# A change to a kernel

A Trainium2 kernel in Tile for eight cores. Each change is traced through the code before it is run; then its result is given, and at the end why.

## The inputs

From the reference program:

~~~python
D_MODEL = 1024
BATCH = 1
SEQ = 1024
DEPTH = 2
GRID_W = 64
CTX_LEN = 256
ATTN_HEADS = 4
ATTN_HEAD_DIM = 64
ATTN_V_DIM = 2 * ATTN_HEAD_DIM
ATTN_WIDTH = ATTN_HEADS * ATTN_V_DIM
QK_WIDTH = ATTN_HEADS * 2 * ATTN_HEAD_DIM
POOL_WINDOWS = (2, 4, 8, 16)
POOL_WIDTH = D_MODEL // 4
POOL_GROUP = POOL_WIDTH // len(POOL_WINDOWS)
CONV_WIDTH = D_MODEL // 4
CONV_KERNEL = 31
CONV_PAD = CONV_KERNEL // 2
MIX_WIDTH = ATTN_WIDTH + POOL_WIDTH + CONV_WIDTH
IN_WIDTH = 2 * QK_WIDTH + ATTN_WIDTH + POOL_WIDTH + 2 * CONV_WIDTH
SPLITS = (QK_WIDTH, 2 * QK_WIDTH, 2 * QK_WIDTH + ATTN_WIDTH,
          2 * QK_WIDTH + ATTN_WIDTH + POOL_WIDTH,
          2 * QK_WIDTH + ATTN_WIDTH + POOL_WIDTH + CONV_WIDTH)
FFN_HIDDEN = ((8 * D_MODEL + 3 * 256 - 1) // (3 * 256)) * 256
ROPE_THETA = 10000.0
EPS = 1e-6
BLOCK_Q = 128
kernel_name = "hybrid_diffattn_pool_conformer_dit"
~~~

The reference program's inputs, by name, type and shape, before any split over the cores:

~~~text
x: bfloat16 [1, 1024, 1024]
c: bfloat16 [1, 1024]
ctx: bfloat16 [1, 256, 1024]
c_ctx: bfloat16 [1024]
w_mod: bfloat16 [2, 1024, 6144]
b_mod: bfloat16 [2, 6144]
norm1_g: bfloat16 [2, 1024]
w_in: bfloat16 [2, 1024, 2304]
q_norm_g: bfloat16 [2, 64]
k_norm_g: bfloat16 [2, 64]
lambda_q1: bfloat16 [2, 64]
lambda_k1: bfloat16 [2, 64]
lambda_q2: bfloat16 [2, 64]
lambda_k2: bfloat16 [2, 64]
subln_g: bfloat16 [2, 128]
pool_w: bfloat16 [2, 4, 64, 64]
pool_scale: bfloat16 [2, 256]
conv_dw_w: bfloat16 [2, 31, 256]
conv_dw_b: bfloat16 [2, 256]
conv_ln_g: bfloat16 [2, 256]
conv_ln_b: bfloat16 [2, 256]
w_out: bfloat16 [2, 1024, 1024]
norm2_g: bfloat16 [2, 1024]
w_ffn_in: bfloat16 [2, 1024, 5632]
w_ffn_out: bfloat16 [2, 2816, 1024]
~~~

## The kernel

This version passes the check below. Parts that the changes do not touch are left out, as marked.

~~~python
import math
import numpy as np
import concourse.bass as bass
from concourse import mybir
F32 = mybir.dt.float32
F16 = mybir.dt.float16
BF = mybir.dt.bfloat16
ACT = mybir.ActivationFunctionType
OP = mybir.AluOpType
AX = mybir.AxisListType
ALL8 = ("core_a", "core_b", "hbm")
GROUPS = [list(range(8))]
NT = 160
# ... lines 14 to 20 stand in the diff
        "ctx": (None, ALL8, None),
        "w_mod": (None, None, ALL8),
        "b_mod": (None, ALL8),
    }
def _tables():
# ... lines 26 to 36 left out
    S = sin[:, pair].T * sign[:, None]
    tab = np.zeros((8, 128, 640), np.float32)
    wins = [[2, 4], [8, 16]]
    for r in range(8):
# ... lines 41 to 43 left out
        for ch in range(2):
            for hf in range(2):
                w = wins[ch][hf]
                for (off, n, L) in ((8, 128, 1024), (152, 32, 256)):
                    tt = r * n + np.arange(n)
                    lo = np.clip(tt - w // 2, 0, L)
# ... lines 50 to 53 left out
def kernel(tc, ins, outs):
    nc = tc.nc
    V, S, G, T = nc.vector, nc.scalar, nc.gpsimd, nc.tensor
# ... lines 57 to 60 left out
    with ExitStack() as es:
        K = es.enter_context(tc.sbuf_pool(name="const", bufs=1))
        W = es.enter_context(tc.sbuf_pool(name="wst", bufs=NRING))
        A = es.enter_context(tc.sbuf_pool(name="act", bufs=1))
        R2 = es.enter_context(tc.sbuf_pool(name="rot", bufs=2))
# ... lines 66 to 73 stand in the diff
                              reason="load behind the send's source")
        crow = K.tile([16, 128], BF, name="crow")
        nc.sync.dma_start(out=crow[0:8, :], in_=ins["c"][0, :].rearrange("(a b) -> a b", b=128))
        nc.sync.dma_start(out=crow[8:16, :], in_=ins["c_ctx"][:].rearrange("(a b) -> a b", b=128))
        eye32 = K.tile([128, 128], F32, name="eye32")
        nc.sync.dma_start(out=eye32[:], in_=eye_d[:, :])
        xrow = A.tile([128, 1024], BF, name="xrow", tag="xr", bufs=2)
# ... lines 81 to 84 left out
        def load_wmod(l):
            src = ins["w_mod"][l].rearrange("(c p) n -> p c n", p=128)
            wmod[l] = []
            for i in range(2):
                t = W.tile([128, 4096], BF, name="ws", tag="ws")
                v = t[:, 0:3072].rearrange("p (a b) -> p a b", b=768)
                for q in range(2):
                    nc.sync.dma_start(out=v[:, 2 * q:2 * q + 2, :], in_=src[:, 4 * i + 2 * q:4 * i + 2 * q + 2, :])
                wmod[l].append(v)
        rowE = K.tile([32, 128], BF, name="rowE")
        rowC = K.tile([124, 128], BF, name="rowC")
        rowD = K.tile([34, 128], BF, name="rowD")
        S.dma_start(out=rowE[0:12, :], in_=ins["b_mod"].rearrange("l (a b) -> (l a) b", b=128))
# ... lines 98 to 103 stand in the diff
        tab = K.tile([128, 640], F32, name="tab_sb")
        lamr = K.tile([128, 2, 4, 64], BF, name="lamr")
# ... lines 106 to 112 stand in the diff
                o += r
            for i, nm in enumerate(("lambda_q1", "lambda_k1", "lambda_q2", "lambda_k2")):
                nc.sync.dma_start(out=lamr[:, :, i, :], in_=ins[nm][:, :].unsqueeze(0).to_broadcast([128, 2, 64]))
            for l in range(2):
                for h in range(2):
                    nc.sync.dma_start(out=pw[h * 64:(h + 1) * 64, l, :, h * 64:(h + 1) * 64],
                                      in_=ins["pool_w"][l].rearrange("(c h) d e -> h d c e", h=2)[h])
        S.preload_act_table_set("natural_log_exp_and_others")
        epsc = K.tile([128, 1], F32, name="epsc")
# ... lines 122 to 124 left out
        def rsq(o, i, bias):
            S.activation(out=o, in_=i, func=ACT.Ln, bias=bias)
            S.activation(out=o, in_=o, func=ACT.Exp, scale=-0.5)
        def sigm(o, i):
            V.tensor_scalar(out=o, in0=i, scalar1=-1.0, scalar2=43.0, op0=OP.mult, op1=OP.min)
            S.activation(out=o, in_=o, func=ACT.Exp)
            S.activation(out=o, in_=o, func=ACT.Ln, bias=onec[:o.shape[0], 0:1])
            S.activation(out=o, in_=o, func=ACT.Exp, scale=-1.0)
        slabs = {}
        def slab(l, key, parts, shape, gate=None):
            t = W.tile([128, 4096], BF, name="ws", tag="ws")
            n = 1
            for d in shape:
                n *= d
            v = t[:, 0:n].rearrange("p (a b) -> p a b", b=shape[1])
            for (sl, s) in parts:
                d = nc.sync.dma_start(out=v[sl] if sl is not None else v, in_=s)
                if gate is not None:
# ... lines 143 to 151 stand in the diff
            win_slab(l, "v", 1024, 512)
            win_slab(l, "ab", 1792, 512)
            win_slab(l, "up", 1536, 256)
        def load_wout(l, gate):
            src = ins["w_out"][l].rearrange("(c p) n -> p c n", p=128)
            for j in range(2):
                slab(l, ("wo", j), [((ALLP, slice(4 * i, 4 * i + 4), ALLP), src[:, 4 * i:4 * i + 4, j * 512:(j + 1) * 512])
                                    for i in range(2)], [8, 512], gate)
        def load_ffn_in(l, js, gate):
            w = ins["w_ffn_in"][l].rearrange("(c p) n -> p c n", p=128)
            for j in js:
                slab(l, ("fi", j), [((ALLP, ALLP, slice(0, 256)), w[:, :, j * 256:(j + 1) * 256]),
                                    ((ALLP, ALLP, slice(256, 512)), w[:, :, 2816 + j * 256:2816 + (j + 1) * 256])], [8, 512], gate)
        def load_ffn_out(l):
            w = ins["w_ffn_out"][l].rearrange("(c p) n -> p c n", p=128)
            if l == 0:
                for j in range(6):
                    n = min(4, 22 - 4 * j)
                    slab(l, ("fo", j), [((ALLP, slice(2 * i, 2 * i + 2), ALLP), w[:, 4 * j + 2 * i:4 * j + 2 * i + 2, :])
                                        for i in range(n // 2)], [n, 1024])
            else:
                for mp in range(4):
                    for hf in range(2):
                        slab(l, ("fo", mp, hf), [(None, w[:, 11 * hf:11 * hf + 11, mp * 256:(mp + 1) * 256])], [11, 256])
        eyeb = K.tile([128, 128], BF, name="eyeb")
        eyeh = K.tile([128, 128], F16, name="eyeh")
        V.tensor_copy(out=eyeb[:], in_=eye32[:])
        ones = {}
        for n in (1024, 256, 128):
            ones[n] = K.tile([128, 128], BF, name=f"ones{n}")
            V.memset(ones[n][:], 1.0 / n)
        ones256h = K.tile([128, 128], F16, name="ones256h")
# ... lines 184 to 191 left out
        V.tensor_copy(out=c32[:], in_=pc[:, 0:16])
# ... lines 193 to 195 left out
        V.tensor_tensor(out=csl[:], in0=cth[:], in1=c32[:], op=OP.mult)
        cs = K.tile([128, 8, 4], F16, name="cs")
        V.tensor_copy(out=cs[:, :, 0:2], in_=csl[:].rearrange("p (d c) -> p c d", d=2))
        V.tensor_tensor(out=cs[:, :, 2:4], in0=csl[:].rearrange("p (d c) -> p c d", d=2), in1=cs[:, :, 0:2], op=OP.subtract)
        V.tensor_copy(out=eyeh[:], in_=eye32[:])
        mod = [K.tile([128, 8, 12], F32, name=f"mod{l}") for l in range(2)]
        modmine = [K.tile([128, 6, 2], F32, name=f"modmine{l}") for l in range(2)]
        def buffers(l):
# ... lines 204 to 211 left out
            d["hs"] = A.tile([128, hf], F16, name=f"hs{l}", tag="hs", bufs=1)
            d["hr"] = A.tile([128, 10, hf], F16, name=f"hr{l}", tag="hr", bufs=1)
# ... lines 214 to 216 left out
        bufs = [buffers(0)]
# ... lines 218 to 223 left out
        def send(dst, src, **kw):
            s = cc.sems[sem_i[0]]
            sem_i[0] += 1
            inc = cc.remote_dma_broadcast_einops(dst, src, remote_sem=s, **kw)
# ... lines 228 to 234 left out
        V.tensor_copy(out=parE[:], in_=ppe[:, 0:32])
        def mods_partial(l):
            pm = psg()
            for j in range(6):
                for c in range(8):
                    T.matmul(pm[:, j * 4:(j + 1) * 4], lhsT=wmod[l][c // 4][:, c % 4, j * 128:(j + 1) * 128], rhs=cs[:, c, :],
                             start=(c == 0), stop=(c == 7))
            pmv = pm[:, 0:24].rearrange("p (j q) -> p j q", q=4)
# ... lines 243 to 254 stand in the diff
        win_slab(0, "up", 1536, 256)
        load_wmod(1)
        xT = A.tile([128, 8, NT], F32, name="xT")
        for half in range(2):
            px = psS()
            pxb = px[:].bitcast(BF)
# ... lines 261 to 267 left out
        class Norm:
            def __init__(self, l, which, n, hl):
                self.l, self.which, self.n, self.hl = l, which, n, hl
                self.sq = A.tile([128, 8, NT], BF, name="xsq", tag="xsq", bufs=1)
# ... lines 272 to 277 left out
            def finish(self, gcol):
                l, which, n, hl = self.l, self.which, self.n, self.hl
                rstd = A.tile([128, NT], F32, name="rstd", tag="rstd", bufs=2)
                rsq(rstd[:, 0:n], self.pm[:, 0:n], epsc[:, 0:1])
                xn = A.tile([128, 8, NT], F32, name="xn", tag="xn", bufs=1)
                h = A.tile([128, 8, NT], F16, name="h", tag="h", bufs=1)
                lo = A.tile([128, 8, NT], F16, name="hlo", tag="hlo", bufs=1) if hl else None
                Am = A.tile([128, 8, 2], F32, name="Am", tag="Am", bufs=2)
# ... lines 286 to 318 left out
        h, hlo = norm.finish(parE[:, 12:20])
        swap = [i ^ 1 for i in range(32)]
        ropeT = []
        def rope_tables(l):
            gsw = K.tile([128, 2], F32, name=f"gsw{l}")
            gq = parE[:, 28 + l:32:2]
            V.stream_shuffle(out=gsw[:], in_=gq, mask=swap)
            rt = K.tile([128, 4, 128], F32, name=f"rope{l}")
            eng = V if l == 0 else G
            for i in (1, 0):
                eng.tensor_scalar(out=rt[:, 2 * i, :], in0=tab[:, 0:128], scalar1=parE[:, 28 + l + 2 * i:29 + l + 2 * i], scalar2=None, op0=OP.mult)
                eng.tensor_scalar(out=rt[:, 2 * i + 1, :], in0=tab[:, 128:256], scalar1=gsw[:, i:i + 1], scalar2=None, op0=OP.mult)
# ... lines 331 to 354 stand in the diff
        lams = K.tile([128, 4], F32, name="lams")
        V.tensor_reduce(out=lams[:], in_=lamp[:], axis=AX.X, op=OP.add)
        lame = K.tile([128, 4], F32, name="lame")
        S.activation(out=lame[:], in_=lams[:], func=ACT.Exp)
        lamc = []
# ... lines 360 to 377 left out
        def qk(l, key, isk, h, lo, n, ps, write):
            w = slabs[(l, key)]
            parts = [h] if lo is None else [h, lo]
            for b in range(2):
                for hh in range(2):
# ... lines 383 to 385 left out
                    for c in range(8):
                        for src in parts:
                            T.matmul(ps[:, b * 512 + hh * NT:b * 512 + hh * NT + n], lhsT=w[:, c, m * 128:(m + 1) * 128],
                                     rhs=src[:, c, 0:n], start=(i == 0), stop=(i == nmm - 1))
                            i += 1
                pv = ps[:, b * 512:b * 512 + 2 * NT].rearrange("p (h t) -> p h t", t=NT)
                sq = R2.tile([128, 2, NT], F16, name="qsq")
                S.activation(out=sq[:, :, 0:n], in_=pv[:, :, 0:n], func=ACT.Square, scale=1.0 / 16)
# ... lines 394 to 411 stand in the diff
            nhl = 2 if full else 1
            streams = [(15, 128, 8, 128), (173, 32, 152, 32)][:2 if full else 1]
            conds = [(0, 0, NX), (1, NX, NT)] if full else [(0, 0, NX)]
            B = bufs[l]
            ks5 = B["ks"][:].rearrange("p (h u) (l t) -> p h u l t", u=2, l=nhl)
# ... lines 417 to 440 stand in the diff
                    t1v = t1[:, hh, :].rearrange("p (u t) -> p u t", u=2)
                    rx = rstd[:, hh, 0:NX].rearrange("p (u t) -> p u t", u=2)
# ... lines 443 to 450 stand in the diff
                        for (d0, d1, s0, s1) in ((0, 64, 0, NX), (64, 80, NX, NT)):
                            yv = y[:, hh, s0:s1].rearrange("p (u t) -> p u t", u=2)
                            S.copy(out=qs5[:, hd, :, 0, d0:d1], in_=yv)
                            last_q[0] = V.tensor_tensor(out=qs5[:, hd, :, 1, d0:d1], in0=yv, in1=qs5[:, hd, :, 0, d0:d1], op=OP.subtract)
            sA, sB = psS(), psS()
            qk(l, "k", 1, h, hlo, NT, sA, wr_k)
            send(B["kr"][:], B["ks"][:], **A2A)
# ... lines 458 to 461 left out
            pv = sA[:, 1024:1536]
# ... lines 463 to 465 left out
            S.copy(out=vs5[:, :, 0, 0:128], in_=pvh)
            V.tensor_copy(out=vs5[:, :, 1, 0:128], in_=pvh)
            pvc = psg()
            for m in range(4):
                for c in range(8):
                    T.matmul(pvc[:, m * 32:(m + 1) * 32], lhsT=wv[:, c, m * 128:(m + 1) * 128], rhs=h[:, c, NX:NT],
                             start=(c == 0), stop=(c == 7))
# ... lines 473 to 481 stand in the diff
            pa, pb = sB[:, 1024:1536], psg()
            for (ps, off) in ((pb, 256), (pa, 0)):
                for m in range(2):
                    for c in range(8):
                        T.matmul(ps[:, m * NT:m * NT + n], lhsT=wab[:, c, off + m * 128:off + (m + 1) * 128], rhs=h[:, c, 0:n],
                                 start=(c == 0), stop=(c == 7))
            pav = pa[:, 0:2 * NT].rearrange("p (m t) -> p m t", t=NT)
# ... lines 489 to 497 stand in the diff
                for c in range(8):
                    T.matmul(pu[:, m * NT:m * NT + n], lhsT=wup[:, c, m * 128:(m + 1) * 128], rhs=h[:, c, 0:n],
                             start=(c == 0), stop=(c == 7))
            puv = pu[:, 0:2 * NT].rearrange("p (m t) -> p m t", t=NT)
            S.copy(out=P[:, :, 8:136], in_=puv[:, :, 0:NX])
            if full:
                S.copy(out=P[:, :, 152:184], in_=puv[:, :, NX:NT])
            nst = len(streams)
            def cvw(ap, s):
                return ap[:, s * 60:(s + 1) * 60].rearrange("p (c t) -> p c t", t=30)
            def plw(ap, s):
                return ap[:, nst * 60 + s * 32:nst * 60 + (s + 1) * 32].rearrange("p (c t) -> p c t", t=16)
            for s, (eo, en, po, pn) in enumerate(streams):
                ch, phv = cvw(B["hs"], s), plw(B["hs"], s)
                G.tensor_copy(out=ch[:, :, 0:15], in_=E[:, :, eo:eo + 15])
                G.tensor_copy(out=ch[:, :, 15:30], in_=E[:, :, eo + en - 15:eo + en])
# ... lines 514 to 520 stand in the diff
            prods = [(0, 0), (1, 0), (0, 1)] if full else [(0, 0)]
            qx = A.tile([128, 5, 2, 128], F16, name="qx", tag="qx", bufs=1)
            for b in range(4):
                qv = qr[:, 2 * b:2 * b + 2, :].rearrange("p s (l t) -> p l s t", l=nhl)
                for li in range(nhl):
                    V.tensor_copy(out=qx[:, b, li, :].rearrange("p (s t) -> p s t", s=2), in_=qv[:, li, :, 0:64])
            if full:
                qv = qr[:].rearrange("p s (l t) -> p l s t", l=nhl)
                for li in range(nhl):
                    G.tensor_copy(out=qx[:, 4, li, :].rearrange("p (s t) -> p s t", s=8), in_=qv[:, li, :, 64:80])
            vctx = A.tile([128, 2, 128], F16, name="vctx", tag="vctx", bufs=1)
# ... lines 532 to 564 stand in the diff
                for b in range(c0 // 128, c1 // 128):
                    i1 = rstd[:, b * 128 - c0:(b + 1) * 128 - c0]
                    i0 = o32[:, b * 128:(b + 1) * 128]
                    if b < 4:
                        dst, ns = B["os"][:, 2 * b:2 * b + 2, 0:64], 2
                    else:
# ... lines 571 to 591 stand in the diff
                                rhs = kv[c * 64:(c + 1) * 64, 4 * blk_i:4 * blk_i + 4, ki, 0:NX]
                                o = so[c][:, blk_i * 512:(blk_i + 1) * 512].rearrange("p (r t) -> p r t", t=128)
                            else:
# ... lines 595 to 607 stand in the diff
                        T.matmul(pa_[:, k * 128:(k + 1) * 128], lhsT=p1[:, kt * 128:(kt + 1) * 128], rhs=d1[:], start=False, stop=True)
# ... lines 609 to 615 stand in the diff
                    else:
# ... lines 617 to 693 stand in the diff
                V.tensor_copy(out=mix[:, 0:4, 0:NX].rearrange("p h (u t) -> p h u t", u=2), in_=orv[:, :, :, 0:64])
                V.tensor_copy(out=mix[:, 0:4, NX:NT].rearrange("p h (u t) -> p h u t", u=2), in_=orv[:, :, :, 64:80])
            def mixc(c):
                if c < 4 and not full:
                    return B["or"][:, 2 * c:2 * c + 2, :].rearrange("p u t -> p (u t)")
                return mix[:, c, 0:n]
# ... lines 700 to 717 left out
            for ms in BANKS:
                for m in ms:
                    for c in (0, 1, 2, 3):
                        mm = T.matmul(accm(m), lhsT=slabs[(l, ("wo", m // 4))][:, c, (m % 4) * 128:(m % 4 + 1) * 128], rhs=mixc(c),
# ... lines 722 to 725 left out
            if l == 0:
                bufs.append(buffers(1))
                b1 = bufs[1]
                cc = cc_es.enter_context(tc.collective(
                    replica_groups=GROUPS, sems=5,
                    shared_outs=[b1["kr"][:], b1["qr"][:], b1["vr"][:], b1["or"][:], b1["hr"][:, 1:9, :]]))
            else:
                fin = A.tile([128, 8, 128], BF, name="fin", tag="xr", bufs=2)
                orow = A.tile([128, 1024], BF, name="orow", tag="xr", bufs=2)
# ... lines 735 to 741 stand in the diff
                    pg, pu_ = psg(), psg()
                else:
                    s_ = psS()
                    pg, pu_ = s_[:, 0:512], s_[:, 512:1024]
# ... lines 746 to 752 left out
                tg = R2.tile([128, 2, NT], F32, name="tg", tag="tg")
                last_tanh = S.activation(out=tg[:, :, 0:n], in_=gv, func=ACT.Tanh, scale=0.5)
                V.scalar_tensor_tensor(out=tg[:, :, 0:n], in0=tg[:, :, 0:n], scalar=1.0, in1=gv, op0=OP.add, op1=OP.mult)
                V.tensor_tensor(out=f[:, 2 * j:2 * j + 2, 0:n], in0=tg[:, :, 0:n], in1=uv, op=OP.mult)
# ... lines 757 to 763 stand in the diff
                load_in(1)
                acc = psS()
                for c in range(16):
                    for m in range(8):
                        T.matmul(accm(m), lhsT=slabs[(l, ("fo", c // 4))][:, c % 4, m * 128:(m + 1) * 128], rhs=f[:, c, 0:n],
                                 start=(c == 0 and m % 3 == 0), stop=False)
                norm = Norm(1, 0, NT, False)
                for ms in BANKS:
                    for m in ms:
                        for c in range(16, 22):
                            mm = T.matmul(accm(m), lhsT=slabs[(l, ("fo", c // 4))][:, c % 4, m * 128:(m + 1) * 128], rhs=f[:, c, 0:n],
                                          start=False, stop=(c == 21 and m == ms[-1]))
                    residual(g2h, ms, mm, norm)
                h, hlo = norm.finish(parE[:, 20:28])
# ... lines 778 to 794 left out
~~~

## The check

Each version is built for the chip and then run in the instruction-level simulator with its race detector on. The run must end, and the outputs must be finite and agree with the reference within bounds. A version can fail by a data race, a semaphore race, a deadlock, NaN or inf, wrong values, a read of memory that it has not written, or a refusal by the build. The simulator fills memory that was never written with NaN and refuses most reads of bytes that still belong to an earlier tile. Tile gives a tile its slot at its first write; tiles of one tag take their slots in the order in which the code first writes them, while other ready work may be reordered; a deadlock over slots is found when the kernel is built.

## Change 1, to the kernel above

~~~diff
--- before.py
+++ after.py
@@ -14,7 +14,7 @@
 NX = 128
 NC_ = 32
 EPS = 1e-6
-NRING = 8
+NRING = 11
 def input_shard_spec():
     return {
         "x": (None, ALL8, None),
@@ -66,8 +66,12 @@
         PS = es.enter_context(tc.psum_pool(name="ps", bufs=2))
         def psS():
             return PS.tile([128, 1536], F32, name="S", tag="S", bufs=2)
-        def psg(dt=F32):
-            return PS.tile([128, 512 if dt == F32 else 1024], dt, name="g", tag="g", bufs=2)
+        flip = [0]
+        def psg(dt=F32, tag=None):
+            if tag is None:
+                tag = "gx"[flip[0] % 2]
+                flip[0] += 1
+            return PS.tile([128, 512 if dt == F32 else 1024], dt, name=tag, tag=tag, bufs=1)
         def after(ins, on):
             tc.add_manual_dep(ins.ins, on.ins.name,
                               mybir.DependencyInfo(mybir.DependencyClass.Sync, mybir.DependencyReason.DATA),
@@ -98,6 +102,7 @@
         S.dma_start(out=rowE[12:28, :], in_=ins["norm1_g"].rearrange("l (a b) -> (l a) b", b=128))
         S.dma_start(out=rowE[28:30, :].rearrange("p (u d) -> p u d", u=2), in_=ins["q_norm_g"][:, :].unsqueeze(1).to_broadcast([2, 2, 64]))
         S.dma_start(out=rowE[30:32, :].rearrange("p (u d) -> p u d", u=2), in_=ins["k_norm_g"][:, :].unsqueeze(1).to_broadcast([2, 2, 64]))
+        S.dma_start(out=rowC[:], in_=ins["conv_dw_w"].rearrange("l k (a b) -> (l k a) b", b=128))
         load_wmod(0)
         pid_s = nc.sync.partition_id()
         pid_v = nc.vector.partition_id()
@@ -106,7 +111,6 @@
         pw = K.tile([128, 2, 2, 128], BF, name="pw")
         V.memset(pw[:], 0.0)
         def small_loads():
-            nc.sync.dma_start(out=rowC[:], in_=ins["conv_dw_w"].rearrange("l k (a b) -> (l k a) b", b=128))
             o = 0
             for nm, r in (("norm2_g", 16), ("pool_scale", 4), ("conv_dw_b", 4), ("conv_ln_g", 4), ("conv_ln_b", 4), ("subln_g", 2)):
                 nc.sync.dma_start(out=rowD[o:o + r, :], in_=ins[nm].rearrange("l (a b) -> (l a) b", b=128))
@@ -143,9 +147,9 @@
                     after(d, gate)
             slabs[(l, key)] = v
         ALLP = slice(None)
-        def win_slab(l, key, n0, n):
+        def win_slab(l, key, n0, n, gate=None):
             src = ins["w_in"][l].rearrange("(c p) n -> p c n", p=128)
-            slab(l, key, [((ALLP, slice(4 * i, 4 * i + 4), ALLP), src[:, 4 * i:4 * i + 4, n0:n0 + n]) for i in range(2)], [8, n])
+            slab(l, key, [((ALLP, slice(4 * i, 4 * i + 4), ALLP), src[:, 4 * i:4 * i + 4, n0:n0 + n]) for i in range(2)], [8, n], gate)
         def load_in(l):
             win_slab(l, "k", 512, 512)
             win_slab(l, "q", 0, 512)
@@ -243,12 +247,31 @@
             mm = modmine[l]
             lo = K.tile([128, 6, 2], F32, name=f"modlo{l}")
             V.tensor_tensor(out=lo[:], in0=pmv[:, :, 2:4], in1=parE[:, 6 * l:6 * l + 6].unsqueeze(2).to_broadcast([128, 6, 2]), op=OP.add)
-            V.tensor_tensor(out=mm[:], in0=pmv[:, :, 0:2], in1=lo[:], op=OP.add)
+            last = V.tensor_tensor(out=mm[:], in0=pmv[:, :, 0:2], in1=lo[:], op=OP.add)
+            mm_ins = last
             send(mod[l][:], mm[:].rearrange("p a b -> p (a b)"), **REP)
-        mods_partial(0)
+            return mm_ins
         win_slab(0, "k", 512, 512)
         nc.sync.dma_start(out=tab[:], in_=tab_d[bass.ds(pid_s, 1), :, :].rearrange("o p f -> (o p) f"))
-        win_slab(0, "q", 0, 512)
+        parC = K.tile([128, 124], F32, name="parC")
+        ppc = psg(BF)
+        T.transpose(ppc[:, 0:124], rowC[:], eyeb[0:124, 0:124])
+        V.tensor_copy(out=parC[:], in_=ppc[:, 0:124])
+        diag = [None, None]
+        def build_diag(l, eng, a, b, step):
+            if diag[l] is None:
+                diag[l] = A.tile([128, 62, 128], BF, name="diag", tag="big", bufs=1)
+            for j in range(a, b, step):
+                n = min(step, b - j)
+                eng.tensor_tensor(out=diag[l][:, j:j + n, :], in0=eyeb[:].unsqueeze(1).to_broadcast([128, n, 128]),
+                                  in1=parC[:, 62 * l + j:62 * l + j + n].unsqueeze(2).to_broadcast([128, n, 128]), op=OP.mult)
+        build_diag(0, V, 0, 28, 4)
+        mm0 = mods_partial(0)
+        wps = psg()
+        for i in range(9):
+            w_ = T.matmul(wps[:], lhsT=eyeb[:], rhs=xrow[:, 0:512], start=True, stop=True)
+            after(w_, mm0)
+        win_slab(0, "q", 0, 512, mm0)
         small_loads()
         win_slab(0, "v", 1024, 512)
         win_slab(0, "ab", 1792, 512)
@@ -331,24 +354,11 @@
             ropeT.append(rt)
         rope_tables(0)
         invc = tab[:, 256:640].rearrange("p (c t) -> p c t", t=192)
-        parC = K.tile([128, 124], F32, name="parC")
-        ppc = psg(BF)
-        T.transpose(ppc[:, 0:124], rowC[:], eyeb[0:124, 0:124])
-        V.tensor_copy(out=parC[:], in_=ppc[:, 0:124])
         parD = K.tile([128, 34], F32, name="parD")
         ppd = psg(BF)
         T.transpose(ppd[:, 0:34], rowD[:], eyeb[0:34, 0:34])
         V.tensor_copy(out=parD[:], in_=ppd[:, 0:34])
-        diag = [None, None]
-        def build_diag(l):
-            dg = A.tile([128, 62, 128], BF, name="diag", tag="big", bufs=1)
-            step, eng = (4, V) if l == 0 else (2, G)
-            for j in range(0, 62, step):
-                n = min(step, 62 - j)
-                eng.tensor_tensor(out=dg[:, j:j + n, :], in0=eyeb[:].unsqueeze(1).to_broadcast([128, n, 128]),
-                                  in1=parC[:, 62 * l + j:62 * l + j + n].unsqueeze(2).to_broadcast([128, n, 128]), op=OP.mult)
-            diag[l] = dg
-        build_diag(0)
+        build_diag(0, G, 28, 62, 2)
         lamp = K.tile([128, 4, 64], F32, name="lamp")
         V.tensor_tensor(out=lamp[:], in0=lamr[:].rearrange("p l (a b) d -> p (l a) b d", b=2)[:, :, 0, :],
                         in1=lamr[:].rearrange("p l (a b) d -> p (l a) b d", b=2)[:, :, 1, :], op=OP.mult)
@@ -394,18 +404,21 @@
                 pm = psg()
                 pmv = pm[:, 0:2 * NT].rearrange("p (h t) -> p h t", t=NT)
                 T.matmul(pmv[:, :, 0:n], lhsT=blk[:], rhs=sq[:, :, 0:n], start=True, stop=True)
-                rstd = R2.tile([128, 2, NT], F32, name="qrstd")
+                tp1 = R2.tile([128, 640], F32, name="tp1", tag="p", bufs=4)
+                tp2 = R2.tile([128, 640], F32, name="tp2", tag="p", bufs=4)
+                rstd = tp1[:, 0:320].rearrange("p (h t) -> p h t", h=2)
+                y = tp1[:, 320:640].rearrange("p (h t) -> p h t", h=2)
                 rsq(rstd[:, :, 0:n], pmv[:, :, 0:n], epsc[:, 0:1])
                 rt = ropeT[l]
                 Ct = rt[:, 2 * isk, :].unsqueeze(1).to_broadcast([128, 2, NX])
                 St = rt[:, 2 * isk + 1, :].unsqueeze(1).to_broadcast([128, 2, NX])
-                sw = R2.tile([128, 2, NX], F32, name="qsw")
-                V.stream_shuffle(out=sw[:], in_=pv[:, :, 0:NX], mask=swap)
-                t1 = R2.tile([128, 2, NX], F32, name="qt1")
-                V.tensor_tensor(out=t1[:], in0=pv[:, :, 0:NX], in1=Ct, op=OP.mult)
-                G.tensor_tensor(out=sw[:], in0=sw[:], in1=St, op=OP.mult)
-                V.tensor_tensor(out=t1[:], in0=t1[:], in1=sw[:], op=OP.add)
-                write(b, t1, pv, rstd)
+                sw = tp2[:, 0:256].rearrange("p (h t) -> p h t", h=2)
+                V.stream_shuffle(out=sw, in_=pv[:, :, 0:NX], mask=swap)
+                t1 = tp2[:, 256:512].rearrange("p (h t) -> p h t", h=2)
+                V.tensor_tensor(out=t1, in0=pv[:, :, 0:NX], in1=Ct, op=OP.mult)
+                G.tensor_tensor(out=sw, in0=sw, in1=St, op=OP.mult)
+                V.tensor_tensor(out=t1, in0=t1, in1=sw, op=OP.add)
+                write(b, t1, pv, rstd, y)
         for l in range(2):
             full = l == 0
             n = NT if full else NX
@@ -417,24 +430,23 @@
             qs5 = B["qs"][:].rearrange("p (h u) (l t) -> p h u l t", u=2, l=nhl)
             kg = parE[:, 30 + l:31 + l]
             qg = parE[:, 28 + l:29 + l]
-            def wr_k(b, t1, pv, rstd):
+            def wr_k(b, t1, pv, rstd, y):
                 hs = slice(2 * b, 2 * b + 2)
                 if full:
-                    y = R2.tile([128, 2, NT], F32, name="qy")
                     yx, yc = y[:, :, 0:NX], y[:, :, NX:NT]
                 else:
                     yx, yc = ks5[:, hs, 0, 0, 0:NX], ks5[:, hs, 0, 0, NX:NT]
-                V.tensor_tensor(out=yx, in0=t1[:], in1=rstd[:, :, 0:NX], op=OP.mult)
+                V.tensor_tensor(out=yx, in0=t1, in1=rstd[:, :, 0:NX], op=OP.mult)
                 V.scalar_tensor_tensor(out=yc, in0=pv[:, :, NX:NT], scalar=kg, in1=rstd[:, :, NX:NT], op0=OP.mult, op1=OP.mult)
                 if full:
-                    S.copy(out=ks5[:, hs, 0, 0, :], in_=y[:])
-                    V.tensor_tensor(out=ks5[:, hs, 0, 1, :], in0=y[:], in1=ks5[:, hs, 0, 0, :], op=OP.subtract)
+                    S.copy(out=ks5[:, hs, 0, 0, :], in_=y)
+                    V.tensor_tensor(out=ks5[:, hs, 0, 1, :], in0=y, in1=ks5[:, hs, 0, 0, :], op=OP.subtract)
                     G.tensor_copy(out=ks5[:, hs, 1, 0, :], in_=ks5[:, hs, 0, 0, :])
                     S.copy(out=ks5[:, hs, 1, 1, :], in_=ks5[:, hs, 0, 1, :])
                 else:
                     S.copy(out=ks5[:, hs, 1, 0, :], in_=ks5[:, hs, 0, 0, :])
             last_q = [None]
-            def wr_q(b, t1, pv, rstd):
+            def wr_q(b, t1, pv, rstd, y):
                 for hh in range(2):
                     hd = 2 * b + hh
                     hx = qs5[:, hd, :, 0, 0:64]
@@ -443,8 +455,7 @@
                     if not full:
                         last_q[0] = V.tensor_tensor(out=hx, in0=t1v, in1=rx, op=OP.mult)
                 if full:
-                    y = R2.tile([128, 2, NT], F32, name="qy")
-                    V.tensor_tensor(out=y[:, :, 0:NX], in0=t1[:], in1=rstd[:, :, 0:NX], op=OP.mult)
+                    V.tensor_tensor(out=y[:, :, 0:NX], in0=t1, in1=rstd[:, :, 0:NX], op=OP.mult)
                     V.scalar_tensor_tensor(out=y[:, :, NX:NT], in0=pv[:, :, NX:NT], scalar=qg, in1=rstd[:, :, NX:NT], op0=OP.mult, op1=OP.mult)
                     for hh in range(2):
                         hd = 2 * b + hh
@@ -473,9 +484,8 @@
             last_v = V.tensor_copy(out=vs5[:, :, :, 128:160],
                                    in_=pvc[:, 0:128].rearrange("p (h t) -> p h t", h=4).unsqueeze(2).to_broadcast([128, 4, 2, 32]))
             send(B["vr"][:], B["vs"][:], **A2A)
-            load_wout(l, last_v)
-            load_ffn_in(l, range(11), last_v)
-            load_ffn_out(l)
+            load_wout(l, None)
+            load_ffn_in(l, range(2), None)
             E = A.tile([128, 2, 220], F16, name="E", tag="E", bufs=1)
             P = A.tile([128, 2, 192], F16, name="P", tag="P", bufs=1)
             wab = slabs[(l, "ab")]
@@ -489,9 +499,9 @@
             pbv = pb[:, 0:2 * NT].rearrange("p (m t) -> p m t", t=NT)
             th = R2.tile([128, 2, NT], F32, name="th", tag="tg")
             sigm(th[:, :, 0:n], pbv[:, :, 0:n])
-            V.tensor_tensor(out=E[:, :, 15:143], in0=th[:, :, 0:NX], in1=pav[:, :, 0:NX], op=OP.mult)
+            last_e = V.tensor_tensor(out=E[:, :, 15:143], in0=th[:, :, 0:NX], in1=pav[:, :, 0:NX], op=OP.mult)
             if full:
-                V.tensor_tensor(out=E[:, :, 173:205], in0=th[:, :, NX:NT], in1=pav[:, :, NX:NT], op=OP.mult)
+                last_e = V.tensor_tensor(out=E[:, :, 173:205], in0=th[:, :, NX:NT], in1=pav[:, :, NX:NT], op=OP.mult)
             wup = slabs[(l, "up")]
             pu = psg()
             for m in range(2):
@@ -514,7 +524,11 @@
                 G.tensor_copy(out=phv[:, :, 0:8], in_=P[:, :, po:po + 8])
                 G.tensor_copy(out=phv[:, :, 8:16], in_=P[:, :, po + pn - 8:po + pn])
             send(B["hr"][:, 1:9, :], B["hs"][:], **REP)
-            mix = A.tile([128, 8, NT], F16, name="mix", tag="mix", bufs=1)
+            load_ffn_in(l, range(2, 11), last_e)
+            load_ffn_out(l)
+            if l == 0:
+                mods_partial(1)
+            mix = A.tile([128, 8, NT], F16, name="mix", tag="hlo", bufs=1)
             kr, qr, vr = B["kr"], B["qr"], B["vr"]
             kv = kr[:].rearrange("p r (l t) -> p r l t", l=nhl)
             rs, nl, ep, sg = lamc[l]
@@ -532,33 +546,43 @@
             vtc = A.tile([128, 8, 32], F16, name="vtc", tag="vtc", bufs=1)
             def ctx_v():
                 G.tensor_copy(out=vtc[:], in_=vr[:, :, 128:160])
-                pt = psg(F16)
+                pt = psg(F16, tag="x")
                 for j in range(2):
                     T.transpose(pt[:, j * 128:(j + 1) * 128], vtc[:, 4 * j:4 * j + 4, :].rearrange("p r t -> p (r t)"), eyeh[:])
                 V.tensor_copy(out=vctx[:].rearrange("p a b -> p (a b)"), in_=pt[:, 0:256])
-            def softmax(sc_ap, width):
-                mx = R2.tile([128, 1], F32, name="mx", bufs=4)
-                V.tensor_reduce(out=mx[:], in_=sc_ap, axis=AX.X, op=OP.max)
-                nb = R2.tile([128, 1], F32, name="nb", bufs=4)
-                V.tensor_scalar(out=nb[:], in0=mx[:], scalar1=-0.125, scalar2=None, op0=OP.mult)
-                p = R2.tile([128, 1280], F16, name="p", bufs=4)
-                z = R2.tile([128, 1], F32, name="z", bufs=4)
-                S.activation(out=p[:, 0:width], in_=sc_ap, func=ACT.Exp, bias=nb[:, 0:1], scale=0.125, accum_out=z[:, 0:1])
-                r = R2.tile([128, 1], F32, name="r", bufs=4)
-                V.reciprocal(out=r[:], in_=z[:])
-                return p, r
+            def softmax2(so, width):
+                mxs = R2.tile([128, 2, 4], F32, name="mxs", bufs=2)
+                nch = (width + 511) // 512
+                for i in range(nch):
+                    for c in range(2):
+                        V.tensor_reduce(out=mxs[:, c, i:i + 1], in_=so[c][:, i * 512:min(width, (i + 1) * 512)], axis=AX.X, op=OP.max)
+                res = []
+                for c in range(2):
+                    nb = R2.tile([128, 1], F32, name="nb", bufs=4)
+                    if nch > 1:
+                        V.tensor_reduce(out=nb[:], in_=mxs[:, c, 0:nch], axis=AX.X, op=OP.max)
+                        V.tensor_scalar(out=nb[:], in0=nb[:], scalar1=-0.125, scalar2=None, op0=OP.mult)
+                    else:
+                        V.tensor_scalar(out=nb[:], in0=mxs[:, c, 0:1], scalar1=-0.125, scalar2=None, op0=OP.mult)
+                    p = R2.tile([128, 1280], F16, name="p", tag="p", bufs=4)
+                    z = R2.tile([128, 1], F32, name="z", bufs=4)
+                    S.activation(out=p[:, 0:width], in_=so[c][:, 0:width], func=ACT.Exp, bias=nb[:, 0:1], scale=0.125, accum_out=z[:, 0:1])
+                    r = R2.tile([128, 1], F32, name="r", bufs=4)
+                    V.reciprocal(out=r[:], in_=z[:])
+                    res.append((p, r))
+                return res
             def diags(r0, r1):
                 d0 = R2.tile([128, 128], F16, name="d0")
                 d1 = R2.tile([128, 128], F16, name="d1")
                 V.tensor_scalar(out=d0[:], in0=eyeh[:], scalar1=r0[:, 0:1], scalar2=rs[:, 0:1], op0=OP.mult, op1=OP.mult)
                 V.tensor_scalar(out=d1[:], in0=eyeh[:], scalar1=r1[:, 0:1], scalar2=nl[:, 0:1], op0=OP.mult, op1=OP.mult)
                 return d0, d1
-            o32 = A.tile([128, 640], F32, name="o32", tag="o32", bufs=1)
+            o32 = A.tile([128, 640], F32, name="o32", tag="xsq", bufs=1)
             def subln(c0, c1):
                 w_ = c1 - c0
                 sq = R2.tile([128, 384], BF, name="osq", bufs=1)
                 S.activation(out=sq[:, 0:w_], in_=o32[:, c0:c1], func=ACT.Square)
-                pm = psg()
+                pm = psg(tag="x")
                 T.matmul(pm[:, 0:w_], lhsT=ones[128][:], rhs=sq[:, 0:w_], start=True, stop=True)
                 rstd = R2.tile([128, 384], F32, name="orstd", bufs=1)
                 rsq(rstd[:, 0:w_], pm[:, 0:w_], ep[:, 0:1])
@@ -571,21 +595,19 @@
                         dst, ns = B["os"][:, :, 64:80], 8
                     V.scalar_tensor_tensor(out=dst, in0=i0.rearrange("p (s t) -> p s t", s=ns), scalar=sg[:, 0:1],
                                            in1=i1.rearrange("p (s t) -> p s t", s=ns), op0=OP.mult, op1=OP.mult)
-            for b in range(5 if full else 4):
+            def scores(b):
                 isx = b < 4
                 if isx:
                     sps = [psS(), psS()]
                     so = [sps[0][:, :], sps[1][:, :]]
-                    nkt, width = 10, 1280
+                    width, regs = 1280, (0, 1, 2)
                 else:
                     sc_ = psS()
                     so = [sc_[:, 0:512], sc_[:, 512:1024]]
-                    nkt, width = 2, 256
-                for (qi, ki) in prods:
-                    st, sp = (qi, ki) == prods[0], (qi, ki) == prods[-1]
-                    for blk_i in range(3):
-                        if not isx and blk_i < 2:
-                            continue
+                    width, regs = 256, (2,)
+                for blk_i in regs:
+                    for (qi, ki) in prods:
+                        st, sp = (qi, ki) == prods[0], (qi, ki) == prods[-1]
                         for c in range(2):
                             lhs = qx[c * 64:(c + 1) * 64, b, qi, :]
                             if blk_i < 2:
@@ -595,13 +617,88 @@
                                 rhs = kv[c * 64:(c + 1) * 64, :, ki, NX:NT]
                                 o = so[c][:, width - 256:width].rearrange("p (r t) -> p r t", t=32)
                             T.matmul(o, lhsT=lhs, rhs=rhs, start=st, stop=sp)
-                p0, r0 = softmax(so[0][:, 0:width], width)
-                p1, r1 = softmax(so[1][:, 0:width], width)
+                return so, width
+            nblk = 5 if full else 4
+            def halo_and_conv():
+                for s, (eo, en, po, pn) in enumerate(streams):
+                    lft = B["hr"][:, bass.ds(pid_v, 1), :].rearrange("p o f -> p (o f)")
+                    rgt = B["hr"][:, bass.ds(pid_v + 2, 1), :].rearrange("p o f -> p (o f)")
+                    V.tensor_copy(out=E[:, :, eo - 15:eo], in_=cvw(lft, s)[:, :, 15:30])
+                    V.tensor_copy(out=E[:, :, eo + en:eo + en + 15], in_=cvw(rgt, s)[:, :, 0:15])
+                    V.tensor_copy(out=P[:, :, po - 8:po], in_=plw(lft, s)[:, :, 8:16])
+                    V.tensor_copy(out=P[:, :, po + pn:po + pn + 8], in_=plw(rgt, s)[:, :, 0:8])
+                B5 = A.tile([128, 2, 5, 62], F16, name="B5", tag="B5", bufs=1)
+                for j in range(4):
+                    G.tensor_copy(out=B5[:, :, j, :], in_=E[:, :, 32 * j:32 * j + 62])
+                if full:
+                    G.tensor_copy(out=B5[:, :, 4, :], in_=E[:, :, 158:220])
+                nb5 = 5 if full else 4
+                py = psg(tag="x")
+                for ch in range(2):
+                    for tap in range(31):
+                        T.matmul(py[:, ch * NT:ch * NT + n].rearrange("p (j t) -> p j t", t=32), lhsT=diag[l][:, tap * 2 + ch, :],
+                                 rhs=B5[:, ch, 0:nb5, tap:tap + 32], start=(tap == 0), stop=(tap == 30))
+                y16 = A.tile([128, 2, NT], F16, name="y16")
+                for ch in range(2):
+                    S.activation(out=y16[:, ch, 0:n], in_=py[:, ch * NT:ch * NT + n], func=ACT.Identity,
+                                 bias=parD[:, 20 + 2 * l + ch:21 + 2 * l + ch])
+                pmn = psg(tag="x")
+                for ch in range(2):
+                    T.matmul(pmn[:, 0:n], lhsT=ones256h[:], rhs=y16[:, ch, 0:n], start=(ch == 0), stop=(ch == 1))
+                dd = A.tile([128, 2, NT], F32, name="dd")
+                V.tensor_tensor(out=dd[:, :, 0:n], in0=y16[:, :, 0:n], in1=pmn[:, 0:n].unsqueeze(1).to_broadcast([128, 2, n]), op=OP.subtract)
+                dsq = A.tile([128, 2, NT], BF, name="dsq")
+                S.activation(out=dsq[:, :, 0:n], in_=dd[:, :, 0:n], func=ACT.Square)
+                pvr = psg(tag="x")
+                for ch in range(2):
+                    T.matmul(pvr[:, 0:n], lhsT=ones[256][:], rhs=dsq[:, ch, 0:n], start=(ch == 0), stop=(ch == 1))
+                vr_ = A.tile([128, NT], F32, name="vr")
+                rsq(vr_[:, 0:n], pvr[:, 0:n], epsc[:, 0:1])
+                V.tensor_tensor(out=dd[:, :, 0:n], in0=dd[:, :, 0:n], in1=vr_[:, 0:n].unsqueeze(1).to_broadcast([128, 2, n]), op=OP.mult)
+                zt = A.tile([128, 2, NT], F32, name="zt")
+                for ch in range(2):
+                    V.tensor_scalar(out=dd[:, ch, 0:n], in0=dd[:, ch, 0:n], scalar1=parD[:, 24 + 2 * l + ch:25 + 2 * l + ch],
+                                    scalar2=parD[:, 28 + 2 * l + ch:29 + 2 * l + ch], op0=OP.mult, op1=OP.add)
+                sigm(zt[:, :, 0:n], dd[:, :, 0:n])
+                V.tensor_tensor(out=mix[:, 6:8, 0:n], in0=zt[:, :, 0:n], in1=dd[:, :, 0:n], op=OP.mult)
+            def pool_mix():
+                m_ = 192 if full else 144
+                s2 = A.tile([128, 2, 192], F32, name="s2")
+                s4 = A.tile([128, 2, 192], F32, name="s4", tag="h", bufs=1)
+                s8 = A.tile([128, 192], F32, name="s8")
+                s16 = A.tile([128, 192], F32, name="s16")
+                G.tensor_tensor(out=s2[:, :, 1:m_], in0=P[:, :, 0:m_ - 1], in1=P[:, :, 1:m_], op=OP.add)
+                G.tensor_tensor(out=s4[:, :, 2:m_ - 1], in0=s2[:, :, 1:m_ - 2], in1=s2[:, :, 3:m_], op=OP.add)
+                G.tensor_tensor(out=s8[:, 4:m_ - 3], in0=s4[:, 1, 2:m_ - 5], in1=s4[:, 1, 6:m_ - 1], op=OP.add)
+                G.tensor_tensor(out=s16[64:128, 8:m_ - 7], in0=s8[64:128, 4:m_ - 11], in1=s8[64:128, 12:m_ - 3], op=OP.add)
+                Wm = A.tile([128, 2, 192], F32, name="Wm", tag="xn", bufs=1)
+                G.tensor_tensor(out=Wm[0:64, 0, 8:m_ - 8], in0=s2[0:64, 0, 8:m_ - 8], in1=invc[0:64, 0, 8:m_ - 8], op=OP.mult)
+                G.tensor_tensor(out=Wm[64:128, 0, 8:m_ - 8], in0=s4[64:128, 0, 8:m_ - 8], in1=invc[64:128, 0, 8:m_ - 8], op=OP.mult)
+                G.tensor_tensor(out=Wm[0:64, 1, 8:m_ - 8], in0=s8[0:64, 8:m_ - 8], in1=invc[0:64, 1, 8:m_ - 8], op=OP.mult)
+                G.tensor_tensor(out=Wm[64:128, 1, 8:m_ - 8], in0=s16[64:128, 8:m_ - 8], in1=invc[64:128, 1, 8:m_ - 8], op=OP.mult)
+                pmx = A.tile([128, 2, NT], F16, name="pmx")
+                G.tensor_tensor(out=pmx[:, :, 0:NX], in0=Wm[:, :, 8:136], in1=P[:, :, 8:136], op=OP.subtract)
+                if full:
+                    G.tensor_tensor(out=pmx[:, :, NX:NT], in0=Wm[:, :, 152:184], in1=P[:, :, 152:184], op=OP.subtract)
+                pp = psg(tag="x")
+                for ch in range(2):
+                    T.matmul(pp[:, ch * NT:ch * NT + n], lhsT=pw[:, l, ch, :], rhs=pmx[:, ch, 0:n], start=True, stop=True)
+                for ch in range(2):
+                    V.tensor_scalar(out=mix[:, 4 + ch, 0:n], in0=pp[:, ch * NT:ch * NT + n],
+                                    scalar1=parD[:, 16 + 2 * l + ch:17 + 2 * l + ch], scalar2=None, op0=OP.mult)
+            cur = scores(0)
+            for b in range(nblk):
+                isx = b < 4
+                so, width = cur
+                nkt = 10 if isx else 2
+                (p0, r0), (p1, r1) = softmax2(so, width)
+                if b + 1 < nblk:
+                    cur = scores(b + 1)
                 d0, d1 = diags(r0, r1)
                 aT = R2.tile([128, 10, 128], F16, name="aT")
                 for g0 in range(0, nkt, 4):
                     k_n = min(4, nkt - g0)
-                    pa_ = psg()
+                    pa_ = psg(tag="g")
                     for k in range(k_n):
                         kt = g0 + k
                         T.matmul(pa_[:, k * 128:(k + 1) * 128], lhsT=p0[:, kt * 128:(kt + 1) * 128], rhs=d0[:], start=True, stop=False)
@@ -609,7 +706,7 @@
                     S.copy(out=aT[:, g0:g0 + k_n, :], in_=pa_[:, 0:k_n * 128].rearrange("p (k t) -> p k t", t=128))
                 if b == 0:
                     ctx_v()
-                po_ = psg()
+                po_ = psg(tag="x")
                 for kt in range(nkt):
                     if isx:
                         vt = vr[:, kt, 0:128] if kt < 8 else vctx[:, kt - 8, :]
@@ -617,77 +714,15 @@
                         vt = vctx[:, kt, :]
                     T.matmul(po_[:, 0:128], lhsT=vt, rhs=aT[:, kt, :], start=(kt == 0), stop=(kt == nkt - 1))
                 V.tensor_copy(out=o32[:, b * 128:(b + 1) * 128], in_=po_[:, 0:128])
+                if b == 0:
+                    halo_and_conv()
+                if b == 1:
+                    pool_mix()
                 if b == 2:
                     subln(0, 384)
             subln(384, 640 if full else 512)
             send(B["or"][:], B["os"][:], **A2A)
-            for s, (eo, en, po, pn) in enumerate(streams):
-                lft = B["hr"][:, bass.ds(pid_v, 1), :].rearrange("p o f -> p (o f)")
-                rgt = B["hr"][:, bass.ds(pid_v + 2, 1), :].rearrange("p o f -> p (o f)")
-                V.tensor_copy(out=E[:, :, eo - 15:eo], in_=cvw(lft, s)[:, :, 15:30])
-                V.tensor_copy(out=E[:, :, eo + en:eo + en + 15], in_=cvw(rgt, s)[:, :, 0:15])
-                V.tensor_copy(out=P[:, :, po - 8:po], in_=plw(lft, s)[:, :, 8:16])
-                V.tensor_copy(out=P[:, :, po + pn:po + pn + 8], in_=plw(rgt, s)[:, :, 0:8])
-            B5 = A.tile([128, 2, 5, 62], F16, name="B5", tag="B5", bufs=1)
-            for j in range(4):
-                G.tensor_copy(out=B5[:, :, j, :], in_=E[:, :, 32 * j:32 * j + 62])
-            if full:
-                G.tensor_copy(out=B5[:, :, 4, :], in_=E[:, :, 158:220])
-            nb5 = 5 if full else 4
-            py = psg()
-            for ch in range(2):
-                for tap in range(31):
-                    T.matmul(py[:, ch * NT:ch * NT + n].rearrange("p (j t) -> p j t", t=32), lhsT=diag[l][:, tap * 2 + ch, :],
-                             rhs=B5[:, ch, 0:nb5, tap:tap + 32], start=(tap == 0), stop=(tap == 30))
-            y16 = A.tile([128, 2, NT], F16, name="y16")
-            for ch in range(2):
-                S.activation(out=y16[:, ch, 0:n], in_=py[:, ch * NT:ch * NT + n], func=ACT.Identity,
-                             bias=parD[:, 20 + 2 * l + ch:21 + 2 * l + ch])
-            pmn = psg()
-            for ch in range(2):
-                T.matmul(pmn[:, 0:n], lhsT=ones256h[:], rhs=y16[:, ch, 0:n], start=(ch == 0), stop=(ch == 1))
-            dd = A.tile([128, 2, NT], F32, name="dd")
-            V.tensor_tensor(out=dd[:, :, 0:n], in0=y16[:, :, 0:n], in1=pmn[:, 0:n].unsqueeze(1).to_broadcast([128, 2, n]), op=OP.subtract)
-            dsq = A.tile([128, 2, NT], BF, name="dsq")
-            S.activation(out=dsq[:, :, 0:n], in_=dd[:, :, 0:n], func=ACT.Square)
-            pvr = psg()
-            for ch in range(2):
-                T.matmul(pvr[:, 0:n], lhsT=ones[256][:], rhs=dsq[:, ch, 0:n], start=(ch == 0), stop=(ch == 1))
-            vr_ = A.tile([128, NT], F32, name="vr")
-            rsq(vr_[:, 0:n], pvr[:, 0:n], epsc[:, 0:1])
-            V.tensor_tensor(out=dd[:, :, 0:n], in0=dd[:, :, 0:n], in1=vr_[:, 0:n].unsqueeze(1).to_broadcast([128, 2, n]), op=OP.mult)
-            zt = A.tile([128, 2, NT], F32, name="zt")
-            for ch in range(2):
-                V.tensor_scalar(out=dd[:, ch, 0:n], in0=dd[:, ch, 0:n], scalar1=parD[:, 24 + 2 * l + ch:25 + 2 * l + ch],
-                                scalar2=parD[:, 28 + 2 * l + ch:29 + 2 * l + ch], op0=OP.mult, op1=OP.add)
-            sigm(zt[:, :, 0:n], dd[:, :, 0:n])
-            V.tensor_tensor(out=mix[:, 6:8, 0:n], in0=zt[:, :, 0:n], in1=dd[:, :, 0:n], op=OP.mult)
-            m_ = 192 if full else 144
-            s2 = A.tile([128, 2, 192], F32, name="s2")
-            s4 = A.tile([128, 2, 192], F32, name="s4")
-            s8 = A.tile([128, 192], F32, name="s8")
-            s16 = A.tile([128, 192], F32, name="s16")
-            G.tensor_tensor(out=s2[:, :, 1:m_], in0=P[:, :, 0:m_ - 1], in1=P[:, :, 1:m_], op=OP.add)
-            G.tensor_tensor(out=s4[:, :, 2:m_ - 1], in0=s2[:, :, 1:m_ - 2], in1=s2[:, :, 3:m_], op=OP.add)
-            G.tensor_tensor(out=s8[:, 4:m_ - 3], in0=s4[:, 1, 2:m_ - 5], in1=s4[:, 1, 6:m_ - 1], op=OP.add)
-            G.tensor_tensor(out=s16[64:128, 8:m_ - 7], in0=s8[64:128, 4:m_ - 11], in1=s8[64:128, 12:m_ - 3], op=OP.add)
-            Wm = A.tile([128, 2, 192], F32, name="Wm")
-            G.tensor_tensor(out=Wm[0:64, 0, 8:m_ - 8], in0=s2[0:64, 0, 8:m_ - 8], in1=invc[0:64, 0, 8:m_ - 8], op=OP.mult)
-            G.tensor_tensor(out=Wm[64:128, 0, 8:m_ - 8], in0=s4[64:128, 0, 8:m_ - 8], in1=invc[64:128, 0, 8:m_ - 8], op=OP.mult)
-            G.tensor_tensor(out=Wm[0:64, 1, 8:m_ - 8], in0=s8[0:64, 8:m_ - 8], in1=invc[0:64, 1, 8:m_ - 8], op=OP.mult)
-            G.tensor_tensor(out=Wm[64:128, 1, 8:m_ - 8], in0=s16[64:128, 8:m_ - 8], in1=invc[64:128, 1, 8:m_ - 8], op=OP.mult)
-            pmx = A.tile([128, 2, NT], F16, name="pmx")
-            G.tensor_tensor(out=pmx[:, :, 0:NX], in0=Wm[:, :, 8:136], in1=P[:, :, 8:136], op=OP.subtract)
-            if full:
-                G.tensor_tensor(out=pmx[:, :, NX:NT], in0=Wm[:, :, 152:184], in1=P[:, :, 152:184], op=OP.subtract)
-            pp = psg()
-            for ch in range(2):
-                T.matmul(pp[:, ch * NT:ch * NT + n], lhsT=pw[:, l, ch, :], rhs=pmx[:, ch, 0:n], start=True, stop=True)
-            for ch in range(2):
-                V.tensor_scalar(out=mix[:, 4 + ch, 0:n], in0=pp[:, ch * NT:ch * NT + n],
-                                scalar1=parD[:, 16 + 2 * l + ch:17 + 2 * l + ch], scalar2=None, op0=OP.mult)
             if l == 0:
-                mods_partial(1)
                 rope_tables(1)
             orv = B["or"][:].rearrange("p (h u) t -> p h u t", u=2)
             if full:
@@ -735,7 +770,7 @@
                 every = A.tile([128, 8, 1024], BF, name="every", tag="big", bufs=1)
                 cc = cc_es.enter_context(tc.collective(replica_groups=GROUPS, shared_outs=[every[:]], sems=4))
             h2, _ = norm2.finish(parD[:, 8 * l:8 * l + 8])
-            f = A.tile([128, 22, NT], BF, name="f", tag="f", bufs=1)
+            f = A.tile([128, 22, NT], BF, name="f", tag="ks", bufs=1)
             for j in range(11):
                 wf = slabs[(l, ("fi", j))]
                 if j % 3 == 2:
@@ -757,7 +792,7 @@
             if l == 0:
                 with tc.issue_after(last_tanh.ins):
                     S.preload_act_table_set("natural_log_exp_and_others")
-                build_diag(1)
+                build_diag(1, G, 0, 62, 2)
             g2h = A.tile([128, 8, 2], F32, name="g2h", tag="g2h", bufs=2)
             V.tensor_scalar(out=g2h[:], in0=modv(l, 5), scalar1=0.5, scalar2=None, op0=OP.mult)
             if l == 0:
~~~

### Trace

1. Hunks in order.
 - `NRING` 8 to 11: tag "ws", 8192 bytes per partition per slot.
 - `psg`: one tag "g" with two bufs becomes "g" and "x" with one each, alternating unless named.
 - `rowC` load moves to the ScalarE queue.
 - `win_slab` gains `gate`.
 - `mods_partial` returns its last add; `parC` and V's share of `diag` come first; nine matmuls into `wps`; the q slab is gated.
 - `build_diag` is split between V and G.
 - `qk`, `wr_k`, `wr_q`: scratch moves into `tp1`, `tp2`, tag "p".
 - Weight loads are regated; `mods_partial(1)` moves before attention; `mix` takes tag "hlo".
 - `softmax2`, `scores`, `halo_and_conv`, `pool_mix`; `o32` in "xsq", `s4` in "h", `Wm` in "xn", `f` in "ks".

2. PSUM space. "S" has 2 x 3 banks and "g", "x" one each: 8 banks of 2 KiB, the full count the Trainium skill's PSUM page gives. A BF tile of 1024 and an F32 tile of 512 are both 2048 bytes.

3. Can one-slot tags deadlock? At the start: `ppc` takes one tag, `pm` the other, `wps` the first again. `V.tensor_copy(out=parC[:], in_=ppc[:, 0:124])` frees `ppc`, and it waits on rowC and eyeb. `pg, pu_ = psg(), psg()` are consecutive untagged calls, so they differ. In attention `pa_` is always "g", and the "x" users are `pt`, `po_`, `py`, `pmn`, `pvr`, `pp`, and subln's `pm`. Each is drained before the next: `py` by both `y16` activations, `pmn` by the `dd` subtract, `pvr` by `rsq`, `po_` by the copy to `o32`. None of those drains needs a later "x" tile.

4. The new `wps` matmuls: bf16 eyeb stationary, bf16 `xrow[:, 0:512]` moving, 512 fp32 columns, one bank. Each has start=True, so nothing accumulates. Nothing reads `wps`. The load of `xrow` falls in left-out lines 81 to 84; the existing x transposes come later and presumably consume the same tile. `after(w_, mm0)` points at an earlier V add, so no cycle.

5. Does gating q on `mm0` stall the sync queue on itself? `mm0` needs wmod0, crow and eye32 (earlier on sync), and rowE (ScalarE queue). `small_loads` comes later but feeds rowD, lamr and pw, none of which `mm0` reads. The queue moves on.

6. `diag`: V covers j = 0, 4, ..., 24; G covers 28, 30, ..., 60, two each, 17 trips. 28 + 34 = 62. The `if diag[l] is None` makes the tile once. `parC` and `eyeb` are SBUF, legal for G. In layer 1, G writes 0 to 62, and `diag[1]` takes "big" after layer 0's conv matmuls.

7. Ring, 11 slots. First eleven: wmod0 x2, k, q, v, ab, up, wmod1 x2, wo0, wo1. fi0, fi1 take wmod0's slots. fi2 to fi6 take k, q, v, ab, up; fi7, fi8 take wmod1's, freed by `mods_partial(1)`; fi9, fi10 wait on wo0, wo1, freed by the out-projection. fo0 to fo5 wait on fi0 to fi5. Does wo's release need fi9? The out-projection needs mix and `or`, not fi. fi2's gate `last_e` needs ab, resident already. Layer 1: load_in takes fi6 to fi10; wo and fi0 to fi3 take fo0 to fo5; fi4 to fi8 take the layer-1 inputs; fi9, fi10 the wo pair; eight fo slabs take fi0 to fi7. Each waits on an earlier consumer only.

8. Send count. Layer 0 used mod0, k, q, v, hr, or, mod1; now mod1 precedes or. Seven in either order, each with its own `sems` entry, same on every core. Layer 1 still has k, q, v, hr, or for sems=5. wmod1 was loaded in slots 8 and 9 without waiting, so the early send can be fed.

9. `tp1`: columns 0:320 `rstd`, 320:640 `y`, each 2 x 160. `tp2`: 0:256 `sw`, 256:512 `t1`, each 2 x 128. Disjoint, 2560 bytes, the size of `p`. In `wr_k` both parts of `y` (0:128, 128:160) are written before `S.copy`. With layer 1's q, n = 128, and only `rstd[:, hh, 0:NX]` is read. All names are now APs, and `[:]` has been dropped to match. G's product touches only `sw` and SBUF `St`. Four slots, two per trip: the oldest pair's readers are two trips back.

10. `scores`. For b < 4 two S tiles, regs 0, 1, 2; blk 0 fills columns 0:512, blk 1 512:1024, blk 2 1024:1280. Each group is now run to completion over `prods` in its own bank. For b = 4: one tile, banks 0 and 1, columns 0:256 of each. The two row halves c write different banks, which the PSUM page's collision rule requires. Lookahead: `scores(1)` needs both S slots, released by `softmax2` of block 0, emitted before it. At b = 3 `scores(4)` takes one; at the end no call is made.

11. `softmax2`: width 1280 gives chunks 512, 512, 256, entries 0 to 2 written for each c and read as `0:nch`. Width 256 writes only entry 0 and reads only `0:1`. The maximum is the same, so the numbers hold.

12. `halo_and_conv` at b = 0 reads `hr`, sent before attention by every core, so no core waits for a send that itself waits on this read. E's interior was written before. `mix[:, 6:8]` goes to "hlo": hlo's last readers are the q and k matmuls, earlier. Layer 1 has no hlo.

13. Other shared slots. `o32` first write follows the norm's use of xsq; norm2's square comes after subln. `s4` follows the up matmuls on h and precedes h2. `Wm` follows xn. `f`, 7040 bytes, in "ks": `ks` is a send source, so could f overwrite it in flight? The send is an accessor of the tile, and Tile's release depends on all accessors; kr is also consumed before. `ks1` is made before f0 but gets its slot at its first write, in layer 1, after f0. That `buffers` really uses tag "ks" and does not write it lies in left-out lines.

14. Space. Growth 24576. Removed: q scratch 2 x (1280 + 1024 + 1024 + 1280) = 9216, mix 2560, o32 2560, s4 and Wm 3072, f net 7040 − (7040 − 5120) = 5120. About 22528, a net of some 2 KiB. The total cannot be formed from the printed lines.

15. `pool_mix` at b = 1: P's halos were filled at b = 0, interior and indices are unchanged, and `pp` goes to V. All G operands are SBUF.

16. Weighing: no fault found. The riskiest new access is `f` in the slot of the send source `ks`, closed by Tile's release depending on every accessor. Space remains the uncertain point, and then the hidden tag definitions. The forecast is a pass.

Verdict before the run: it passes the check (chance of passing: 77 in 100).

### Result

The version deadlocked.

~~~text
concourse.bass_interp.DeadlockException: Deadlock detected!
Tile ws_807 (needed by I-808, InstDMACopy from kernel.py::145) is waiting for a slot of tag 'ws' (without tag= or offset=, a tile's tag is its name) of pool 'wst' (bufs=11); all of that tag's slots are held by ws_703, ws_706, ws_709, ws_712, ws_786, ws_789, ws_792, ws_795, ws_798, ws_801, ws_804.
Tile vr_1100 (needed by I-1101, InstActivation from kernel.py::130) is waiting for a slot of tag 'vr' (without tag= or offset=, a tile's tag is its name) of pool 'act' (bufs=1); all of that tag's slots are held by vr0_184.
Tile x_1186 (needed by I-1187, InstMatmult from kernel.py::715) is waiting for a slot of tag 'x' (without tag= or offset=, a tile's tag is its name) of pool 'ps' (bufs=1); all of that tag's slots are held by x_1097.
Tile Am_3121 (needed by I-3122, InstTensorScalarPtr from kernel.py::309) is waiting for a slot of tag 'Am' (without tag= or offset=, a tile's tag is its name) of pool 'act' (bufs=2); all of that tag's slots are held by Am_1558, Am_2257.
Tile g_1360 (needed by I-1361, InstMatmult from kernel.py::704) is waiting for a slot of tag 'g' (without tag= or offset=, a tile's tag is its name) of pool 'ps' (bufs=1); all of that tag's slots are held by g_1350.
Tile aT_1349 (needed by I-1359, InstTensorCopy from kernel.py::706) is waiting for a slot of tag 'aT' (without tag= or offset=, a tile's tag is its name) of pool 'rot' (bufs=2); all of that tag's slots are held by aT_1159, aT_1266.
If the tiles on a line above must be live at the same time, raise bufs= for their tag or give some of them another tag.
Core 0, ins I-811, InstDMACopy from kernel.py::145 deadlocked waiting for instruction I-808, InstDMACopy from kernel.py::145 to start in instruction I-811
Core 0, ins I-812, InstDMACopy from kernel.py::145 deadlocked waiting for instruction I-808, InstDMACopy from kernel.py::145 to start in instruction I-812
[cut]
~~~

## Trying a fix

Steps 3 and 12 miss this. The printed part says that `vr_1100`, first written by `rsq` at line 130, wants the only `vr` slot of pool `act`, held by `vr0_184`. `vr_` has `name="vr"` and no tag, so its tag is its name, which layer 0's receive buffer likely shares in a left-out line. The old kernel wrote `vr_` after attention. Moving `halo_and_conv` to `b == 0` makes it wait for V reads of blocks 1 to 4. Block 1's `po_` (`x_1186`) needs `x_1097`, likely `pvr`, which only that `rsq` frees: a cycle. The `g`, `aT`, `Am` and `ws` lines follow; the rest is cut. A repair needs a slot outside `vr`. `rstd` in the same pool has two of equal size, already drained. No other printed name in the moved functions repeats a receive-buffer key.

~~~diff
--- before.py
+++ after.py
@@ -653,5 +653,5 @@
                 for ch in range(2):
                     T.matmul(pvr[:, 0:n], lhsT=ones[256][:], rhs=dsq[:, ch, 0:n], start=(ch == 0), stop=(ch == 1))
-                vr_ = A.tile([128, NT], F32, name="vr")
+                vr_ = A.tile([128, NT], F32, name="cvrstd", tag="rstd", bufs=2)
                 rsq(vr_[:, 0:n], pvr[:, 0:n], epsc[:, 0:1])
                 V.tensor_tensor(out=dd[:, :, 0:n], in0=dd[:, :, 0:n], in1=vr_[:, 0:n].unsqueeze(1).to_broadcast([128, 2, n]), op=OP.mult)
~~~

`vr_` now takes a drained slot of `rstd`, so `rsq` can run, `pvr` frees "x", and block 1's `po_` proceeds; the readers of `vr` then finish. Each `vr_` is read once by the `dd` product before the next norm needs its slot. The tile is the same 640 bytes, so space does not grow. Remaining risk: a later fault hidden by this early stop, in layer 1, the shared `ks` slot or left-out lines. A pass is likelier than not. Chance of passing: 77 in 100.

The patched version passed the check.

The run confirms that moving `vr_` out of tag `vr` cures the fault for the check; the patched version was not run on a chip. The overlap is kept; only the `rstd` slots are now shared with the norms. Corrections to the try: "V reads of blocks 1 to 4" should be TensorE reads of blocks 1 to 3, as block 4 takes `vt = vctx[:, kt, :]`. The message prints that `vr0_184` holds the one slot of tag `vr`; only the allocation of that buffer is left out. "A repair needs a slot outside `vr`" is too strict: a second slot of that tag would also break the cycle, if the space allows. `vr_` is read twice, by the second activation of `rsq` and by the `dd` product.

## Why change 1 failed

A tile without `tag=` or `offset=` is tagged by its name, as the message itself states, and a tag with one slot admits its next tile only after the last use of the one before. Here the next tile is also where the drain of a one-slot PSUM tile writes.

In the passing kernel the same line stood after the attention loop and `send(B["or"][:], B["os"][:], **A2A)`, when every read of layer 0's `vr` was already issued.

On a chip. The build stops while the instructions are being ordered, so no program exists and nothing reaches a chip.

The trace in hindsight. Step 3 fails: "None of those drains needs a later "x" tile". It names `rsq` as the drain of `pvr` without asking where `rsq` writes.

Step 12 followed the reads of `hr` and the write of `mix`, but listed none of the tiles allocated inside the moved function. Step 13 took only slots renamed by `tag=`, missing a tag formed by a name.

The allocation of the receive buffer is left out. Yet `name=f"hr{l}", tag="hr", bufs=1` and `tag="hs"` print its pattern, the change's `tag="ks"` uses it for `f`, and `name="vr"` is printed in a function that follows `kr, qr, vr = B["kr"], B["qr"], B["vr"]`. Step 16's forecast of a pass rested on these closures.

Step 7's count of the ring holds: the message shows eleven slabs held and a twelfth waiting, as it counted for `fi9`.

To carry over. When a block is moved earlier past reads of a long-lived tile, list every tile the block allocates, with the names of those without `tag=` or `offset=` as tags, and compare them with the tiles still live there. For a tag whose slots can all be held, follow the drain's output tile as well as its input.
